# A change to a kernel

A Trainium2 kernel in raw Bass. Each change is traced through the code before it is run; then its result is given, and at the end why.

## The inputs

From the reference program:

~~~python
D_MODEL = 1024
BATCH = 1
SEQ = 1024
DEPTH = 2
DEC_BATCH = 8
DEC_SEQ = 8
PAST_LEN = 8192
PAGE_SIZE = 128
N_MIXERS = 2
N_ATT_LAYERS = (DEPTH + 1) // 2
N_DN_LAYERS = DEPTH // 2
EPS = 1e-6
N_HEADS = 8
HEAD_DIM = D_MODEL // N_HEADS
N_KV_HEADS = 2
GROUP = N_HEADS // N_KV_HEADS
ATT_WIDTH = N_HEADS * HEAD_DIM
IDX_HEADS = 8
IDX_DIM = 64
TOPK_MAX = 256
Q_BLOCK = 128
ATT_SIZES = (ATT_WIDTH, N_KV_HEADS * HEAD_DIM, N_KV_HEADS * HEAD_DIM, IDX_HEADS * IDX_DIM, IDX_DIM, IDX_HEADS, ATT_WIDTH)
ATT_IN = 2 * ATT_WIDTH + 2 * N_KV_HEADS * HEAD_DIM + IDX_HEADS * IDX_DIM + IDX_DIM + IDX_HEADS
DN_HEADS = 8
DN_DK = 128
DN_DV = 128
DN_WIDTH = DN_HEADS * DN_DV
CONV_W = 4
CONV_DIM = 2 * DN_HEADS * DN_DK + DN_WIDTH
CHUNK = 64
DN_IN = CONV_DIM + DN_WIDTH + 2 * DN_HEADS
kernel_name = 'dsa_gated_deltanet_hybrid_step'
_drawn_inputs = setup_inputs
def setup_inputs(seed: int = 0) -> dict:
    key = jax.random.key(seed)
    ks = jax.random.split(key, 24)
    n_pages = PAST_LEN // PAGE_SIZE
    n_pool = (5 * DEC_BATCH * n_pages) // 4
    def nrm(k, shape, scale=1.0):
        return scale * jax.random.normal(k, shape, jnp.float32)
    page_table = jax.random.permutation(ks[7], n_pool)[: DEC_BATCH * n_pages].reshape(DEC_BATCH, n_pages).astype(jnp.int32)
    dt = jnp.exp(jax.random.uniform(ks[20], (N_DN_LAYERS, DN_HEADS), jnp.float32, np.log(1e-3), np.log(1e-1)))
    return {
        'x_prompt': nrm(ks[0], (BATCH, SEQ, D_MODEL)),
        'x_sample': nrm(ks[1], (DEC_BATCH, DEC_SEQ, D_MODEL)),
        'cache_k': nrm(ks[2], (n_pool, PAGE_SIZE, N_ATT_LAYERS, N_KV_HEADS, HEAD_DIM)),
        'cache_v': nrm(ks[3], (n_pool, PAGE_SIZE, N_ATT_LAYERS, N_KV_HEADS, HEAD_DIM)),
        'cache_idx_k': nrm(ks[4], (n_pool, PAGE_SIZE, N_ATT_LAYERS, IDX_DIM)),
        'state_dn_S': nrm(ks[5], (DEC_BATCH, N_DN_LAYERS, DN_HEADS, DN_DK, DN_DV), 0.1),
        'state_dn_conv': nrm(ks[6], (DEC_BATCH, N_DN_LAYERS, CONV_W - 1, CONV_DIM)),
        'page_table': page_table,
        'att_norm': 1.0 + nrm(ks[8], (N_ATT_LAYERS, D_MODEL), 0.05),
        'att_w_in': nrm(ks[9], (N_ATT_LAYERS, D_MODEL, ATT_IN), D_MODEL ** -0.5),
        'att_q_gain': 1.0 + nrm(ks[10], (N_ATT_LAYERS, HEAD_DIM), 0.05),
        'att_k_gain': 1.0 + nrm(ks[11], (N_ATT_LAYERS, HEAD_DIM), 0.05),
        'att_ik_gain': 1.0 + nrm(ks[12], (N_ATT_LAYERS, IDX_DIM), 0.05),
        'att_w_out': nrm(ks[13], (N_ATT_LAYERS, ATT_WIDTH, D_MODEL), ATT_WIDTH ** -0.5),
        'dn_norm': 1.0 + nrm(ks[14], (N_DN_LAYERS, D_MODEL), 0.05),
        'dn_w_in': nrm(ks[15], (N_DN_LAYERS, D_MODEL, DN_IN), D_MODEL ** -0.5),
        'dn_conv_w': nrm(ks[16], (N_DN_LAYERS, CONV_W, CONV_DIM), CONV_W ** -0.5),
        'dn_A_log': jnp.log(jax.random.uniform(ks[17], (N_DN_LAYERS, DN_HEADS), jnp.float32, 1.0, 16.0)),
        'dn_dt_bias': dt + jnp.log(-jnp.expm1(-dt)),
        'dn_o_gain': 1.0 + nrm(ks[18], (N_DN_LAYERS, DN_DV), 0.05),
        'dn_w_out': nrm(ks[19], (N_DN_LAYERS, DN_WIDTH, D_MODEL), DN_WIDTH ** -0.5),
    }
def setup_inputs(seed=0):
    import zlib
    import numpy as np
    out = dict(_drawn_inputs(seed))
    spreads = {}
    factors = {'att_q_gain': 8.0}
    for name, (base, spread) in spreads.items():
        noise = np.random.default_rng([zlib.crc32(name.encode()), seed]).standard_normal(out[name].shape)
        drawn = base * np.exp(spread * noise) if base else spread * noise
        out[name] = __import__('jax').numpy.asarray(drawn.astype(out[name].dtype))
    for name, factor in factors.items():
        out[name] = (out[name] * factor).astype(out[name].dtype)
    return out
~~~

## The kernel

This version passes the check below. Parts that the changes do not touch are left out, as marked.

~~~python
from contextlib import ExitStack
import numpy as np
import concourse.bass as bass
from concourse import mybir
F32 = mybir.dt.float32
I32 = mybir.dt.int32
U32 = mybir.dt.uint32
ALU = mybir.AluOpType
ACT = mybir.ActivationFunctionType
AX = mybir.AxisListType
P = 128
DM = 1024
KT = DM // P
SEQ = 1024
NT = SEQ // P + 1
ROWS = NT * P
DB, DS = 8, 8
NS = DB * DS
# ... lines 19 to 22 left out
H, G, HD = 8, 2, 128
GRP = H // G
IH, ID = 8, 64
TOPK = 256
EPS = 1e-6
NB = SEQ // P
FREE = TOPK // P
KM = [P * i * (i + 1) // 2 for i in range(NB + 1)]
CONV = 3072
CW_TAPS = 4
BIG = 1e30
Q0, K0, V0 = 0, 1024, 1280
IQ0, IK0, IW0, G0 = 1536, 2048, 2112, 2120
# ... lines 36 to 42 stand in the diff
WR = 3
KEYS, RPG = 16, 8
# ... lines 45 to 61 left out
    def link(ins):
        n[0] += 1
        ins.then_inc(sem, 1)
        eng.wait_ge(sem, n[0])
# ... lines 66 to 113 left out
def index_project(nc, env):
    d, keep = env["dram"], env["keep"]
    NTRIO = NT // 3
    XR = 3
    NEW = DS // 2
    with ExitStack() as ctx:
        def sb(name, shape, dt=F32):
            return ctx.enter_context(nc.sbuf_tensor(name, shape, dt))
        def sem(name):
            return new_sem(nc, env, "ix_" + name)
        wq = sb("w_iq", [P, KT, IH * ID])
        wk = sb("w_ik", [P, KT, ID + IH])
        gx = sb("gx", [P, DM])
        gik = sb("gik", [P, ID])
        x = sb("x", [P, XR, DM])
        junk = sb("junk_x", [P, DM])
# ... lines 130 to 155 left out
        ident, xnT, ikT, iw_nat, key_mask = (keep[k] for k in ("ident", "xnT", "ikT", "iw_nat", "key_mask"))
        bd, wred, ikn, idx, kraw = (keep[k] for k in ("iq_blockdiag", "iw_reduce", "ik_new", "idx_page", "kraw"))
        x_in = [sem(f"x_in{i}") for i in range(XR)]
        wq_in, wk_in, const_in, gik_in, causal_in, pt_in = (sem(s) for s in ("wq_in", "wk_in", "const_in", "gik_in", "causal_in", "pt_in"))
        ssx_ok, rsx_ok, xn_ok, tp_done, tp_evac = (sem(s) for s in ("ssx_ok", "rsx_ok", "xn_ok", "tp_done", "tp_evac"))
# ... lines 161 to 165 left out
        iwl_out = env["stores"]["iwl_out"]
        k_in = env["k_in"]
        order = [e for r in range(NTRIO) for e in [("T", n) for n in range(3 * r, 3 * r + 3)] + [("I", n) for n in range(3 * r, 3 * r + 3)]]
        use, uses = {}, 0
# ... lines 170 to 178 left out
        def _(sp):
            def load(n):
                sp.dma_start(x[:, n % XR, :], d["x_all"][n * P:(n + 1) * P, :]).then_inc(x_in[n % XR], 16)
            def store(n):
                sp.wait_ge(ikk_ok, n + 1)
                sp.dma_start(d["ik_all"][n * P:n * P + rows(n).stop, :], ikk[rows(n), n % 2, 0, :]).then_inc(ik_out[n % 2], 16)
# ... lines 185 to 195 stand in the diff
                sp.dma_start(pti[:], d["page_table"].rearrange("b (g k) -> k (b g)", k=16)).then_inc(pt_in, 16)
            sp.dma_start(e16[:], d["c_e16"]).then_inc(pt_in, 16)
# ... lines 198 to 204 stand in the diff
                    sp.wait_ge(ik_taken, 1)
                    with nc.allow_non_contiguous_dma(reason="64 x 8 head weights"):
                        for b in range(DB):
                            sp.dma_start(d["iwl_d"][b].rearrange("h t -> t h"), iw_nat[b * DS:(b + 1) * DS, 0, :]).then_inc(iwl_out, 16)
                        sp.wait_ge(iwl_out, 16 * DB)
# ... lines 210 to 458 left out
def sample_scores(nc, env):
    d, keep = env["dram"], env["keep"]
# ... lines 461 to 463 left out
    with ExitStack() as ctx:
        def sb(name, shape, dt=F32):
            return ctx.enter_context(nc.sbuf_tensor(name, shape, dt))
        def sem(name):
            return new_sem(nc, env, name)
# ... lines 469 to 471 left out
        junk = sb("junk_topk_s", [P, 2 * 8 * P])
        tps = ctx.enter_context(nc.psum_tensor("tps", [P, 2, 4, P], F32))
# ... lines 474 to 476 left out
        ident, scores, bd, wred, ikn, kraw = (keep[k] for k in ("ident", "scores", "iq_blockdiag", "iw_reduce", "ik_new", "kraw"))
# ... lines 478 to 577 left out
def head_project(nc, env, between):
    d, keep = env["dram"], env["keep"]
    m, NC, ACC = NT, 5, 6
    QK = (H + G) * HD
    with ExitStack() as ctx:
        def sb(name, shape, dt=F32):
            return ctx.enter_context(nc.sbuf_tensor(name, shape, dt))
        def sem(name):
            return new_sem(nc, env, "hp_" + name)
# ... lines 587 to 594 left out
        junk = sb("junk_topk_h", [P, 2 * 8 * P])
        ssh = sb("ssh", [P, 2, H + G])
        msh = sb("msh", [P, 2, H + G])
        rsh = sb("rsh", [P, 2, H + G])
        mhalf = sb("mhalf_h", [P, H + G])
        tpb = ctx.enter_context(nc.psum_tensor("tpb", [P, 2, 4, P], F32))
        acc = ctx.enter_context(nc.psum_tensor("acc", [P, ACC, 512], F32))
        ident, xnT, wa, kT, kTn, v_nat = (keep[k] for k in ("ident", "xnT", "w_kvq", "kT", "kT_new", "v_nat"))
        wa_in, wb_in = env["wa_in"], [sem(f"wb_in{c}") for c in range(3)]
        const_in, gains_ok, pool_chain = sem("const_in"), sem("gains_ok"), sem("pool_chain")
        tp_done, tp_evac, mm_done, raw_ok, ssh_ok, rsh_ok, tanh_ok, acc_rd, nat_ok = (
            sem(s) for s in ("tp_done", "tp_evac", "mm_done", "raw_ok", "ssh_ok", "rsh_ok", "tanh_ok", "acc_rd", "nat_ok"))
# ... lines 607 to 700 left out
        def _(act):
            wv = d["att_w_in"].rearrange("l (k p) n -> p (l k) n", p=P)
# ... lines 703 to 809 left out
    keep = env["keep"]
# ... lines 811 to 813 left out
        link = state.setdefault("link", chain(dve, sem))
# ... lines 815 to 824 left out
def prompt_attend(nc, env, between):
    d, keep = env["dram"], env["keep"]
# ... lines 827 to 833 stand in the diff
            return ctx.enter_context(nc.sbuf_tensor(name, shape, dt))
        def sem(name):
            return new_sem(nc, env, name)
        q, gate, x, og = (keep["first_blk"][k] for k in ("q", "gate", "x", "og"))
# ... lines 838 to 840 left out
        rs = sb("rs_blk", [P, H])
        ri = sb("ri_blk", [P, H])
        pT = sb("pT_blk", [P, 2, NB, P])
# ... lines 844 to 850 stand in the diff
        gx_in = sem("gx_in")
        half_ok = sem("half_pa")
        once = env["stores"]["pa_once"]
# ... lines 854 to 856 left out
        y_ok = sem("y_ok")
        exp_ok = sem("p_ok")
        tp_done = sem("tpb_done")
        tp_evac = sem("tpb_evac")
        o_done = sem("ob_done")
        og_ok = sem("og_ok")
        y_out = [env["stores"][f"y1_out{u}"] for u in range(2)]
        dv = sem("dve_chain_pa")
        uses = [("l", 0), ("l", 1)]
        turns = []
        for s in range(NH + 1):
            i, h = divmod(s, H)
# ... lines 869 to 878 left out
        for t in turns:
            tp_at[t] = n
# ... lines 881 to 886 stand in the diff
        @block.sync
# ... lines 888 to 929 left out
        def _(pe):
# ... lines 931 to 945 left out
            def turn(t, src, count):
                for n in range(0, count, 4):
# ... lines 948 to 952 left out
                    ins.then_inc(tp_done, 1)
            def turn_probs(hc):
                pe.wait_ge(exp_ok, hc + 1)
                turn(("p", hc), lm[:, hc % LR, :], tiles(hc))
# ... lines 957 to 966 stand in the diff
                pe.wait_ge(og_ok, (i + 1) * H)
                turn(("og", i), og[:, i % 2, :], H)
            def out_proj(i):
                dst = claim(("y", i))
                pe.wait_ge(tp_evac, turned(("og", i)))
                if i == 0:
                    pe.wait_ge(once, 16)
# ... lines 974 to 994 left out
        def _(act):
            def exps(hc):
                h, w = hc % H, tiles(hc) * P
                act.wait_ge(lm_ok, hc + 1)
                act.activation(lm[:, hc % LR, 0:w], lm[:, hc % LR, 0:w], ACT.Exp, bias=nmx[:, h:h + 1],
                               accum_out=rs[:, h:h + 1]).then_inc(exp_ok, 1)
            def evac(t, count, dst):
                for n in range(0, count, 4):
                    b, m = tp_at[t] + n // 4, min(4, count - n)
                    act.wait_ge(tp_done, b + 1)
                    out, src = dst[:, n:n + m, :].rearrange("p a b -> p (a b)"), tpb[:, b % 2, 0:m, :].rearrange("p a b -> p (a b)")
                    ins = act.mul(out, src, 0.5) if t[0] == "og" else act.copy(out, src)
                    ins.then_inc(tp_evac, 1)
            def out_turned(i):
                if i >= 1:
                    act.wait_ge(ring_done, at["y", i - 1] + 1)
                evac(("og", i), H, ogT)
            exps(0)
            for hc in range(NH):
                i, h = divmod(hc, H)
                if hc + 1 < NH:
                    exps(hc + 1)
                if i == SQUARE_AT and h in (6, 7):
                    t = h - 6
                    act.wait_ge(x1_in[t], 16)
                    if t == 1:
                        act.wait_ge(ss_ok, 1)
                    act.activation(nxt[:, 2, :], nxt[:, t, :], ACT.Square, accum_out=ss[:, t, :]).then_inc(ss_ok, 1)
                if i >= 1 and h == OG_AT:
                    out_turned(i - 1)
                if hc >= 2:
                    act.wait_ge(o_done, hc - 1)
                evac(("p", hc), tiles(hc), pT[:, hc % 2, :, :])
            out_turned(NB - 1)
        @block.vector
        def _(dve):
            link = chain(dve, dv)
            def masked(hc):
                i, h = divmod(hc, H)
                w = tiles(hc) * P
                dve.wait_ge(ring_done, at["l", hc] + 1)
                if hc >= LR:
                    dve.wait_ge(tp_done, turned(("p", hc - LR)))
                link(dve.tensor_tensor_reduce(lm[:, hc % LR, 0:w], ring[:, at["l", hc] % 2, 0:w], key_mask[:, KM[i]:KM[i] + w],
                                              1.0, -3e38, ALU.add, ALU.max, mx[:, h:h + 1]))
                dve.tensor_scalar(nmx[:, h:h + 1], mx[:, h:h + 1], -1.0, None, ALU.mult).then_inc(lm_ok, 1)
            def normed(hc):
                i, h = divmod(hc, H)
                if h == 0:
                    dve.wait_ge(g_in[i % 2], 16 * (i // 2 + 1))
                    if i >= 2:
                        dve.wait_ge(tp_done, turned(("og", i - 2)))
# ... lines 1047 to 1053 stand in the diff
                dve.wait_ge(xb_in[i % 2], 16 * (i // 2 + 1))
                dve.wait_ge(ring_done, at["y", i] + 1)
                dve.tensor_tensor(xv, xv, ring[:, at["y", i] % 2, :], ALU.add).then_inc(y_ok, 1)
            def span(hc):
                i, h = divmod(hc, H)
                return 0.55 * (i + 1) + (14.0 if i >= 1 and h == Y_AT else 0.0)
            total, ahead = sum(span(hc) for hc in range(NH)), 0.0
            masked(0)
            masked(1)
            for hc in range(NH):
                i, h = divmod(hc, H)
                if hc + 2 < NH:
# ... lines 1066 to 1082 left out
        self.size, self.uses, self.at, self.turn, seen = size, uses, {}, {}, {}
# ... lines 1084 to 1096 left out
def dn_inputs(nc, env, between):
    d, keep = env["dram"], env["keep"]
    ident, xT = keep["ident"], keep["xT"]
    XR = 3
    CH = [(CONV, 512), (CONV + 512, 512), (CONV + 1024, 16)]
    with ExitStack() as ctx:
        def sb(name, shape, dt=F32):
            return ctx.enter_context(nc.sbuf_tensor(name, shape, dt))
        def sem(name):
            return new_sem(nc, env, name)
# ... lines 1107 to 1109 left out
        junk = sb("junk_dn", [P, DM])
        gx = ahead[:, 2, :]
        go = sb("gain_o", [P, HD])
        th = sb("tanh_z", [P, 2, DM])
        gz = sb("gz", [P, 2, DM])
        ss, rs = keep["dn_ss"], keep["dn_rs"]
# ... lines 1116 to 1118 left out
        acc = ctx.enter_context(nc.psum_tensor("acc_dn", [P, 6, 512], F32))
        ba, al, dtb, w_ch, cw_n = (keep[k] for k in ("ba", "a_log", "dt_bias", "w_ch", "conv_w_nat"))
        once = sem("dn_once")
        wz_in = [env["stores"]["wz_in0"], sem("wz_in1"), sem("wz_in2")]
        x_in = [env["stores"]["dx_in0"], env["stores"]["dx_in1"], sem("dx_in2")]
        ss_ok, rs_ok, xn_ok = (env["stores"][k] for k in ("dss_ok", "drs_ok", "dxn_ok"))
        tp_done, tp_evac = sem("dtp_done"), sem("dtp_evac")
        mm_done, th_ok, gz_ok, ba_ok, z_rd = sem("dmm_done"), sem("dth_ok"), sem("dgz_ok"), sem("dba_ok"), sem("dz_rd")
# ... lines 1127 to 1131 left out
        def _(sp):
            def rows(n):
                return slice((n + 1) * P, (n + 2) * P)
            def load(n):
                sp.dma_start(x[n % XR], d["y1_d"][rows(n), :]).then_inc(x_in[n % XR], 16)
# ... lines 1137 to 1247 left out
def conv_attend(nc, env, between):
    d, keep = env["dram"], env["keep"]
    ident, xT, kTn, cw, og = (keep[k] for k in ("ident", "xT", "kT_new", "conv_w", "og_s"))
    top_v, top_i = keep["top_v"], keep["top_i"]
    w, cw_n, ba, al, dtb = (keep[k] for k in ("w_ch", "conv_w_nat", "ba", "a_log", "dt_bias"))
# ... lines 1253 to 1273 left out
    with ExitStack() as ctx:
        def sb(name, shape, dt=F32):
            return ctx.enter_context(nc.sbuf_tensor(name, shape, dt))
        def sem(name):
            return new_sem(nc, env, name)
# ... lines 1279 to 1284 left out
        th = sb("th_ch", [P, SEQ])
# ... lines 1286 to 1288 left out
        ri = sb("rev_i", [NS, TOPK])
# ... lines 1290 to 1320 left out
        wo_in, ws_in = ([env["stores"][f"{k}{i}"] for i in range(2)] for k in ("wo_s_in", "ws_in"))
        xs_in, ys_done = env["stores"]["xs_in"], env["stores"]["ys_done"]
# ... lines 1323 to 1327 left out
        rs = sb("rs", [P, 1])
        pT = sb("pT", [P, 2, 3, P])
        acc, mm = keep["acc_ch"], env["mm_ch"]
# ... lines 1331 to 1336 left out
        cw_t, cw_ok, zero_ok, x_ok, tail_ok, tail_t, nb_ok, conv_ok, th_ok, silu_ok = (
# ... lines 1338 to 1341 left out
        sel_in, phys_ok, row_t, row_ok, mask_done, mask_ok = (sem("sel_" + s) for s in ("in", "phys_ok", "row_t", "row_ok", "mask_done", "mask_ok"))
# ... lines 1343 to 1351 left out
        def _(sp):
            wv = d["dn_w_in"].rearrange("l (k p) n -> p (l k) n", p=P)
            def load(c):
                sp.wait_ge(mm, 2 * (c - WR + 1))
                sp.dma_start(w[:, c % WR, :, :], wv[:, :, c * P:(c + 1) * P]).then_inc(w_in[c % WR], 16)
            sp.dma_start(off[:], d["c_parity"]).then_inc(sel_in, 16)
            for b in range(DB):
# ... lines 1359 to 1364 stand in the diff
            sp.dma_start(gnat[:], d["gate_d"][0:NS, :]).then_inc(loads, 16)
# ... lines 1366 to 1586 left out
        def _(dve):
# ... lines 1588 to 1712 left out
            for c in range(NCH):
# ... lines 1714 to 1731 left out
                    step_sizes()
# ... lines 1733 to 1738 stand in the diff
    NCH = CONV // P
# ... lines 1740 to 1745 left out
    with ExitStack() as ctx:
        def sb(name, shape, dt=F32):
            return ctx.enter_context(nc.sbuf_tensor(name, shape, dt))
        def sem(name):
            return new_sem(nc, env, "sm_" + name)
# ... lines 1751 to 1757 stand in the diff
        rs = sb("rs_s", [NS, 1])
        mhalf = sb("mhalf_s", [NS, 1])
        ba = sb("ba_s", [NS, 16])
        al = sb("a_log_s", [NS, H])
        dtb = sb("dt_bias_s", [NS, H])
# ... lines 1763 to 1768 left out
        nat = sb("rows_s", [NS, CONV])
        cb_n, junk = nat[0:NB3, :], nat[:, 0:DM]
        yp = keep["acc_ch"]
        tps = ctx.enter_context(nc.psum_tensor("tp_s", [P, 512], F32))
        bps = ctx.enter_context(nc.psum_tensor("ba_ps", [P, 512], F32))
        acc = ctx.enter_context(nc.psum_tensor("acc_s", [P, 2, 512], F32))
        cbp = ctx.enter_context(nc.psum_tensor("cb_ps", [P, 2, 512], F32))
        beta, g = keep["beta"], keep["g"]
# ... lines 1777 to 1784 stand in the diff
        ga, gb, ach, dch, pch = (sem(s) for s in ("ga", "gb", "act_chain", "dve_chain", "pool_chain"))
        nb_out, front_in, q1_in, gy1_in, ss_in = (env["stores"][k] for k in ("nbs_out", "front_in", "q1_in", "gy1_in", "ss_in"))
        block = ctx.enter_context(nc.Block())
# ... lines 1788 to 1793 stand in the diff
            for name in ("tri", "blk", "m1c", "m2c", "lev"):
                sp.dma_start(keep[name][:].rearrange("p a b -> p (a b)"), d[FRONT[name]]).then_inc(front_in, 16)
            for name in ("bsel", "i16", "b16"):
                sp.dma_start(keep[name][:], d[FRONT[name]]).then_inc(front_in, 16)
            sp.dma_start(keep["qkv_t1"][:], d["qkv_d"][:, :, P:2 * P].rearrange("c e t -> e c t")).then_inc(q1_in, 16)
            for b, half in enumerate((keep["w_out_s"][:].rearrange("p a (b v) -> p (a b) v", v=HD), keep["S_s"][:])):
                sp.dma_start(half, d["state_dn_S"].rearrange("b l h e v -> e (b l h) v")[:, 4 * b * H:4 * (b + 1) * H, :]).then_inc(ss_in, 16)
            sp.dma_start(keep["gz_t1"][:], d["z_d"][P:2 * P, :]).then_inc(gy1_in, 16)
            sp.dma_start(keep["y_t1"][:], d["y1_d"][P:2 * P, :]).then_inc(gy1_in, 16)
# ... lines 1803 to 1807 left out
        def _(pool):
            link = chain(pool, pch)
            link(pool.memset(mhalf[:], -0.5))
            link(pool.memset(th[NS:, :], 0.0))
            link(pool.memset(keep["qkv_t0"][:, :, NS:], 0.0))
            link(pool.memset(beta[NS:, 0, :], 0.0))
            pool.memset(g[NS:, 0, :], 0.0).then_inc(pad_ok, 1)
# ... lines 1815 to 1822 stand in the diff
            spread = keep["home"][:].rearrange("p (h b w t) -> p h b w t", h=H, b=DB, w=2)
            for b in range(DB):
# ... lines 1825 to 1844 stand in the diff
                if u >= 2:
                    pe.wait_ge(row_ok, u - 1)
                for k in range(KT):
                    ins = pe.matmul(acc[0:NS, u % 2, :], xT[:, k, :], w[:, u % 2, k, :], start=(k == 0), stop=(k == KT - 1))
                ins.then_inc(mm, 1)
            def turn(u):
                pe.wait_ge(row_ok, u + 1)
# ... lines 1852 to 1858 left out
            def gates(c):
# ... lines 1860 to 1866 stand in the diff
                ins.then_inc(z_done, 1)
# ... lines 1868 to 1873 left out
            gates(0)
# ... lines 1875 to 1898 stand in the diff
            def squash(n):
                act.wait_ge(conv_ok, n + 1)
                act.activation(thc[:, n * CG:(n + 1) * CG, :], y[:, n * CG:(n + 1) * CG, :], ACT.Tanh).then_inc(tanh_ok, 1)
# ... lines 1902 to 1908 left out
            row(5)
# ... lines 1910 to 1916 stand in the diff
            act.activation(beta[0:NS, 0, :], ba[:, 0:H], ACT.Exp, scale=-1.0).then_inc(ga, 1)
            act.activation(al[:], al[:], ACT.Exp)
# ... lines 1919 to 1937 stand in the diff
                cs = slice(n * CG, (n + 1) * CG)
# ... lines 1939 to 1974 left out
def dn_scan(nc, env):
    d, keep = env["dram"], env["keep"]
    ident, beta, g = keep["ident"], keep["beta"], keep["g"]
    HG = H // 2
    BS = 16
    with ExitStack() as ctx:
        def sb(name, shape, dt=F32):
            return ctx.enter_context(nc.sbuf_tensor(name, shape, dt))
        def sem(name):
            return new_sem(nc, env, "sc_" + name)
        wo = keep["home"][:].rearrange("p (h n) -> p h n", h=H)
        S = sb("S_p", [P, H, HD])
# ... lines 1987 to 1997 left out
        T = sb("T", [P, H, P])
# ... lines 1999 to 2030 left out
        first_tg = ogT
# ... lines 2032 to 2038 stand in the diff
        fa, fb = sem("PA_filled"), sem("PB_filled")
        a_dve, a_act = sem("PA_read_dve"), sem("PA_read_act")
        b_dve, b_act = sem("PB_read_dve"), sem("PB_read_act")
# ... lines 2042 to 2045 left out
        sq_ok, ssr_ok, rso_ok, og_ok, kdm_ok, gsel_ok, s_zero = (
            sem(s) for s in ("sq_ok", "ssr_ok", "rso_ok", "og_ok", "kdm_ok", "gsel_ok", "s_zero"))
        st = [env["stores"][f"y2_out{u}"] for u in range(2)]
        s_out = env["stores"]["s_out"]
# ... lines 2050 to 2095 left out
        ra, rb = Ring(4, ua), Ring(4, ub)
# ... lines 2097 to 2155 left out
        def _(sp):
# ... lines 2157 to 2177 left out
            for n in range(NT):
# ... lines 2179 to 2187 left out
                if n == 0:
                    sp.wait_ge(b_dve, rb.turn["Sn", 0, DB - 1, 1])
                    for b in range(2):
                        sp.dma_start(d["S_s"].rearrange("b h e v -> e (b h) v")[:, 4 * b * H:4 * (b + 1) * H, :], Ss[b]).then_inc(s_out, 16)
                if n >= 1:
                    store_y(n - 1)
                if n + 2 < NT:
                    sp.wait_ge(og_ok, n + 1)
                    load_gz(n + 2)
# ... lines 2197 to 2204 stand in the diff
        @block.tensor
        def _(pe):
            def norm_in(n):
                p = n % 2
                if n == 1:
                    pe.wait_ge(q1_in, 16)
# ... lines 2211 to 2327 left out
            def update(n):
# ... lines 2329 to 2347 left out
                else:
                    for r in range(2):
                        rb.claim(pe, ("Sn", n, r))
                        for h in range(HG):
                            hh = HG * r + h
                            ins = pe.matmul(b4(("Sn", n, r))[:, h, :], kd[:, p, hh, :], u[:, hh, :], start=True, stop=True)
                        ins.then_inc(fb, 1)
# ... lines 2355 to 2361 stand in the diff
            def output(n, r):
                c = rb.claim(pe, ("y", n, r))
                if n == 0:
                    pe.wait_ge(wo_in, 16)
                pe.wait_ge(b_act, rb.turn["oT", n, 1])
# ... lines 2367 to 2371 left out
        def _(act):
# ... lines 2373 to 2453 left out
            def turned(n):
                for r in range(2):
                    act.wait_ge(fb, rb.filled(("oT", n, r)))
                    act.copy(ogT[:, hs(r), :], b4(("oT", n, r))).then_inc(b_act, 1)
# ... lines 2458 to 2519 left out
        def _(dve):
# ... lines 2521 to 2615 left out
            def update(n):
                p = n % 2
                for r in range(2):
# ... lines 2619 to 2621 left out
                    else:
                        dve.wait_ge(b_act, rb.turn["qS", n, r])
                    dve.tensor_tensor(o[:, hs(r), :], b4(("oi", n, r)), qs[:, hs(r), :], ALU.add).then_inc(b_dve, 1)
                if n == 0:
                    for b in range(DB):
                        for r in range(2):
                            dve.wait_ge(fb, rb.filled(("Sn", n, b, r)))
                            for h in range(HG):
# ... lines 2630 to 2636 stand in the diff
                            hh = HG * r + h
                            ins = dve.scalar_tensor_tensor(S[:, hh, :], S[:, hh, :], ex[:, p, 1, hh:hh + 1], b4(("Sn", n, r))[:, h, :], ALU.mult, ALU.add)
                        ins.then_inc(b_dve, 1)
# ... lines 2640 to 2644 left out
            def gated(n):
                p = n % 2
                dve.wait_ge(rso_ok, n + 1)
                if n == 1:
                    dve.wait_ge(gy1_in, 32)
# ... lines 2650 to 2657 stand in the diff
                    dve.wait_ge(gy1_in, 32)
                if n >= 2:
                    dve.wait_ge(y_in[p], loads(n))
                dve.wait_ge(fb, rb.filled(("y", n, r)))
                v = y[p][:, r * 512:(r + 1) * 512]
                dve.tensor_tensor(v, v, PB[:, rb.slot(("y", n, r)), :], ALU.add).then_inc(b_dve, 1)
# ... lines 2664 to 2687 left out
        return np.stack([f(m) for m in same], 1).reshape(P, 2 * P)
# ... lines 2689 to 2697 left out
def build(nc, d):
    with ExitStack() as ctx:
        def sb(name, shape, dt=F32, c=ctx):
# ... lines 2701 to 2707 stand in the diff
        for name, shape, dt in (("top_v", [P, TOPK], F32), ("top_i", [P, TOPK], U32), ("og_s", [P, H, NS], F32), ("kT_new", [P, G, NS], F32),
                                ("xnT", [P, KT, NS + SEQ], F32)):
            keep[name] = late.enter_context(nc.sbuf_tensor(name, shape, dt, side="right"))
        keep["xT"] = keep["xnT"][:, :, NS:]
        late_rows = ctx.enter_context(ExitStack())
        keep["scores"] = late_rows.enter_context(nc.sbuf_tensor("scores", [P, PAST // 2 + DS // 2], F32, side="right"))
        with ExitStack() as att:
# ... lines 2715 to 2721 left out
            extract = extraction(env, stores["extract"])
            with ExitStack() as index:
# ... lines 2724 to 2728 left out
                keep["w_kvq"] = early.enter_context(nc.sbuf_tensor("w_kvq", [P, KT, 1024], F32, side="right"))
# ... lines 2730 to 2738 left out
            for name, shape in (("dn_ahead", [P, 3, DM]), ("w_z0", [P, KT, 512]), ("dn_ss", [P, 2, 1]), ("dn_rs", [P, 2, 1])):
                keep[name] = ahead_rows.enter_context(nc.sbuf_tensor(name, shape, F32, side="right"))
            prompt_attend(nc, env, extract)
        clear_sems(nc, env)
# ... lines 2743 to 2749 stand in the diff
        with ExitStack() as both:
            for name, shape in (("ba", [P, NB, 16]), ("a_log", [P, H]), ("dt_bias", [P, H]), ("w_ch", [P, WR, KT, P]), ("conv_w_nat", [CW_TAPS * CONV // P, P])):
                keep[name] = sb(name, shape, F32, both)
# ... lines 2753 to 2759 left out
        for name, shape in (("qkv_t0", [P, 3 * H, P]), ("gz_t0", [P, DM]), ("qkv_t1", [P, 3 * H, P]), ("gz_t1", [P, DM]), ("y_t1", [P, DM]),
                            ("S_s", [P, DB // 2 * H, HD]), ("tri", [P, 2, P]), ("blk", [P, 2, P]), ("m1c", [P, 2, P]),
                            ("m2c", [P, 2, P]), ("lev", [P, 7, P]), ("bsel", [P, DB]), ("i16", [H * NB, 256]), ("b16", [P, P])):
# ... lines 2763 to 2766 left out
def kernel(**inputs):
# ... lines 2768 to 2771 left out
    a = {k: np.ascontiguousarray(v) for k, v in inputs.items()}
    x_all = np.zeros((ROWS, DM), np.float32)
    x_all[0:NS] = a["x_sample"].reshape(NS, DM)
# ... lines 2775 to 2780 stand in the diff
        d[name] = nc.dram_tensor(f"in_{name}", v.shape, mybir.dt.from_np(v.dtype), kind="ExternalInput").ap()
    scratch = {"qT_d": (ROWS, DM), "iqT_d": (ROWS, IH * ID), "gate_d": (ROWS, DM), "iwl_d": (DB, IH, DS),
               "y1_d": (ROWS, DM), "z_d": (ROWS, DM), "qkv_d": (3 * H, P, ROWS),
# ... lines 2784 to 2786 left out
    for name, shape in scratch.items():
        d[name] = nc.dram_tensor(name, shape, F32, kind="Internal").ap()
    for name, shape in outs.items():
# ... lines 2790 to 2798 left out
~~~

## The check

Each version is built for the chip and then run in the instruction-level simulator with its race detector on. The run must end, and the outputs must be finite and agree with the reference within bounds. A version can fail by a data race, a semaphore race, a deadlock, NaN or inf, wrong values, a read of memory that it has not written, or a refusal by the build. The simulator fills memory that was never written with NaN and refuses most reads of bytes that still belong to an earlier tile.

## Change 1, to the kernel above

~~~diff
--- before.py
+++ after.py
@@ -36,7 +36,7 @@
 ATT_IN = 3144
 PAIRS = ((2, 3), (4, 5), (6, 7))
 UNITS = 34
-TOPK_IN = {"index": (0, 4), "index_late": (4, 15), "sample_scores": (15, 77), "heads": (77, 90), "heads_late": (90, 102)}
+TOPK_IN = {"index": (0, 4), "index_late": (4, 15), "sample_scores": (15, 76), "heads": (76, 90), "heads_late": (90, 102)}
 NX = 3 * TOPK // 8
 NX_P, NX_B = 38, 75
 NX_C = 0
@@ -185,11 +185,13 @@
             wv = d["att_w_in"].rearrange("l (k p) n -> p (l k) n", p=P)
             load(0)
             sp.dma_start(ident[:], d["c_ident"]).then_inc(const_in, 16)
-            sp.dma_start(gx[:], d["att_norm"][0:1, :].partition_broadcast(P)).then_inc(const_in, 16)
+            sp.dma_start(gx[:], d["att_norm_rows"]).then_inc(const_in, 16)
             load(1)
             load(2)
+            sp.dma_start(wk[:], wv[:, :, IK0:G0]).then_inc(wk_in, 16)
             sp.dma_start(gik[:], d["att_ik_gain"][0:1, :].partition_broadcast(P)).then_inc(gik_in, 16)
-            sp.dma_start(wk[:], wv[:, :, IK0:G0]).then_inc(wk_in, 16)
+            sp.wait_ge(tp_done, use["T", 0] + 2)
+            load(XR)
             sp.dma_start(wq[:], wv[:, :, IQ0:IK0]).then_inc(wq_in, 16)
             sp.dma_start(causal[:], d["c_causal"]).then_inc(causal_in, 16)
             with nc.allow_non_contiguous_dma(reason="512 page ids"):
@@ -198,7 +200,7 @@
             sp.dma_start(j8[:], d["c_j8"]).then_inc(pt_in, 16)
             sp.dma_start(delta16[:], d["c_delta16"]).then_inc(pt_in, 16)
             for n in range(NT):
-                if n + XR < NT:
+                if 1 <= n < NT - XR:
                     sp.wait_ge(tp_done, use["T", n] + 2)
                     load(n + XR)
                 if n == 2:
@@ -827,7 +829,8 @@
     ident, kT, v_nat, key_mask, wo = (keep[k] for k in ("ident", "kT", "v_nat", "key_mask", "wo"))
     NH = NB * H
     LR = 3
-    OG_AT, Y_AT, RES_AT = 2, 3, 4
+    OG_AT, Y_AT, RES_AT = 3, 4, 5
+    OR = 4
     SQUARE_AT, NORM_AT = 3, 6
     with ExitStack() as ctx:
         def sb(name, shape, dt=F32):
@@ -844,7 +847,7 @@
         ogT = sb("ogT_blk", [P, H, P])
         ring = ctx.enter_context(nc.psum_tensor("ring", [P, 2, SEQ], F32))
         tpb = ctx.enter_context(nc.psum_tensor("tp_blk", [P, 2, 4, P], F32))
-        ops = ctx.enter_context(nc.psum_tensor("o_blk", [P, 2, 512], F32))
+        o_blk = ctx.enter_context(nc.psum_tensor("o_blk", [P, 2, 512], F32))
         nxt, ss, rss = keep["dn_ahead"], keep["dn_ss"], keep["dn_rs"]
         mhalf = sb("mhalf_pa", [P, 1])
         x1_in, ss_ok, rs_ok, xn_ok = [env["stores"]["dx_in0"], env["stores"]["dx_in1"]], *(env["stores"][k] for k in ("dss_ok", "drs_ok", "dxn_ok"))
@@ -881,6 +884,8 @@
             n += 2 if t[0] == "og" else (t[1] // H + 4) // 4
         def tiles(hc):
             return hc // H + 1
+        def head_out(hc):
+            return o_blk[:, hc % 2, hc // 2 % 2 * 256:hc // 2 % 2 * 256 + HD]
         def turned(t):
             return tp_at[t] + (2 if t[0] == "og" else (tiles(t[1]) + 3) // 4)
         block = ctx.enter_context(nc.Block())
@@ -957,10 +962,10 @@
             def weigh(hc):
                 g = hc % H // GRP
                 pe.wait_ge(tp_evac, turned(("p", hc)))
-                if hc >= 2:
-                    pe.wait_ge(og_ok, hc - 1)
+                if hc >= OR:
+                    pe.wait_ge(og_ok, hc - OR + 1)
                 for k in range(tiles(hc)):
-                    ins = pe.matmul(ops[:, hc % 2, 0:HD], pT[:, hc % 2, k, :], v_nat[:, k + 1, g * HD:(g + 1) * HD],
+                    ins = pe.matmul(head_out(hc), pT[:, hc % 2, k, :], v_nat[:, k + 1, g * HD:(g + 1) * HD],
                                     start=(k == 0), stop=(k == tiles(hc) - 1))
                 ins.then_inc(o_done, 1)
             def turn_out(i):
@@ -1047,7 +1052,7 @@
                 dve.wait_ge(exp_ok, hc + 1)
                 link(dve.reciprocal(ri[:, h:h + 1], rs[:, h:h + 1]))
                 dve.wait_ge(o_done, hc + 1)
-                dve.scalar_tensor_tensor(og[:, i % 2, h * HD:(h + 1) * HD], ops[:, hc % 2, 0:HD], ri[:, h:h + 1],
+                dve.scalar_tensor_tensor(og[:, i % 2, h * HD:(h + 1) * HD], head_out(hc), ri[:, h:h + 1],
                                          gate[:, i % 2, h * HD:(h + 1) * HD], ALU.mult, ALU.mult).then_inc(og_ok, 1)
             def residual(i):
                 xv = x[:, i % 2, :]
@@ -1359,6 +1364,7 @@
                 for u in range(2):
                     sp.dma_start(pti[u * NS + b * DS:u * NS + (b + 1) * DS, :],
                                  d["page_table"][b:b + 1, u * NPG // 2:(u + 1) * NPG // 2].partition_broadcast(DS)).then_inc(sel_in, 16)
+            sp.dma_start(keep["dn_gain"][:], d["dn_norm_cols"]).then_inc(env["stores"]["dg_in"], 16)
             sp.dma_start(eq[:].rearrange("p a b -> p (a b)"), d["c_expand_q"]).then_inc(sel_in, 16)
             sp.dma_start(cmn[:], d["c_new_allowed"]).then_inc(sel_in, 16)
             sp.dma_start(qs[:], d["qT_d"][0:P, :].rearrange("p (a b) -> p a b", a=H)[:, :, 0:NS]).then_inc(loads, 16)
@@ -1733,6 +1739,11 @@
                 if c == GATES_AT + 1:
                     decays()
             gated_conv(NCH - 1)
+            dve.wait_ge(xs_in, 16)
+            for c in range(2):
+                v = keep["y_t0"][0:NS, c * 512:(c + 1) * 512]
+                dve.wait_ge(ys_done, c + 1)
+                link(dve.tensor_tensor(v, v, acc[0:NS, c, :], ALU.add))
 def dn_sample(nc, env):
     d, keep = env["dram"], env["keep"]
     ident, cw = keep["ident"], keep["conv_w"]
@@ -1751,7 +1762,6 @@
         wz = sb("w_z_s", [P, KT, 1040])
         w = keep["home"][:].rearrange("p (a k n) -> p a k n", a=2, k=KT)
         x, th = keep["y_t0"], keep["gz_t0"]
-        gx = sb("gain_dn_s", [NS, DM])
         go = sb("gain_o_s", [NS, HD])
         xT = sb("xT_s", [P, KT, NS])
         ss = sb("ss_s", [NS, 1])
@@ -1777,8 +1787,8 @@
         once = sem("once")
         wz_in, cb_in = sem("wz_in"), sem("cb_in")
         w_in = [env["stores"]["ws_in0"], env["stores"]["ws_in1"]]
-        xs_in, ys_done = env["stores"]["xs_in"], env["stores"]["ys_done"]
-        y_ok, ss_ok, rs_ok, xn_ok, tp_done, xT_ok = (sem(s) for s in ("y_ok", "ss_ok", "rs_ok", "xn_ok", "tp_done", "xT_ok"))
+        rsh = sb("rs_half_s", [NS, 1])
+        ss_ok, rs_ok, go_ok, tp_done, xT_ok = (sem(s) for s in ("ss_ok", "rs_ok", "go_ok", "tp_done", "xT_ok"))
         z_done, ba_done, th_ok, z_rd, gz_ok, ba_ok = (sem(s) for s in ("z_done", "ba_done", "th_ok", "z_rd", "gz_ok", "ba_ok"))
         cb_done, cb_ok, mm, x_ok, conv_ok, tanh_ok, silu_ok = (sem(s) for s in ("cb_done", "cb_ok", "mm", "x_ok", "conv_ok", "tanh_ok", "silu_ok"))
         row_ok, tr_done, pad_ok = (sem(s) for s in ("row_ok", "tr_done", "pad_ok"))
@@ -1788,6 +1798,12 @@
         wv = d["dn_w_in"].rearrange("l (k p) n -> p (l k) n", p=P)
         @block.sync
         def _(sp):
+            sp.wait_ge(ss_ok, 1)
+            sp.dma_start(cb_n, d["state_dn_conv"].rearrange("b l i n -> (b l i) n")).then_inc(cb_in, 16)
+            sp.dma_start(go[:], d["dn_o_gain"][0:1, :].partition_broadcast(NS)).then_inc(once, 16)
+            sp.dma_start(al[:], d["dn_A_log"][0:1, :].partition_broadcast(NS)).then_inc(once, 16)
+            sp.dma_start(dtb[:], d["dn_dt_bias"][0:1, :].partition_broadcast(NS)).then_inc(once, 16)
+            sp.dma_start(wz[:], wv[:, :, CONV:CONV + 1040]).then_inc(wz_in, 16)
             for n in range(2, CONV // 512):
                 sp.wait_ge(mm, n - 1)
                 sp.dma_start(w[:, n % 2, :, :], wv[:, :, n * 512:(n + 1) * 512]).then_inc(w_in[n % 2], 16)
@@ -1815,8 +1831,8 @@
             pool.wait_ge(ss_ok, 1)
             link(pool.tensor_scalar(ss[:], ss[:], 1.0 / DM, EPS, ALU.mult, ALU.add))
             pool.tensor_tensor(rs[:], ss[:], mhalf[:], ALU.pow).then_inc(rs_ok, 1)
-            pool.wait_ge(once, 64)
-            link(pool.tensor_scalar(go[:], go[:], 0.5, None, ALU.mult))
+            pool.wait_ge(rs_ok, 1)
+            pool.tensor_scalar(rsh[:], rs[:], 0.5, None, ALU.mult).then_inc(rs_ok, 1)
             pool.wait_ge(mm, NR)
             link(pool.memset(keep["home"][:], 0.0))
             pool.wait_ge(silu_ok, 2)
@@ -1825,20 +1841,20 @@
                 t = slice(b * DS, (b + 1) * DS)
                 for w, first in ((0, H), (1, 0)):
                     link(pool.tensor_copy(spread[:, :, b, w, t], y[:, first:first + H, t]))
+            pool.wait_ge(go_ok, 1)
             for c in range(2):
                 v = th[0:NS, c * 512:(c + 1) * 512].rearrange("p (h e) -> p h e", h=H // 2)
                 pool.wait_ge(z_rd, c + 1)
                 pool.tensor_tensor(v, v, go[:].unsqueeze(1).broadcast_to([NS, H // 2, HD]), ALU.mult).then_inc(gz_ok, 1)
         @block.tensor
         def _(pe):
+            for k in range(KT):
+                ins = pe.transpose(tps[:, k * NS:(k + 1) * NS], x[0:NS, k * P:(k + 1) * P], ident[0:NS, 0:NS])
+            ins.then_inc(tp_done, 1)
             pe.wait_ge(cb_in, 16)
             for c in range(NCH):
                 ins = pe.transpose(cbp[:, c // 16, (c % 16) * NB3:(c % 16 + 1) * NB3], cb_n[:, c * P:(c + 1) * P], ident[0:NB3, 0:NB3])
             ins.then_inc(cb_done, 1)
-            pe.wait_ge(xn_ok, 1)
-            for k in range(KT):
-                ins = pe.transpose(tps[:, k * NS:(k + 1) * NS], junk[:, k * P:(k + 1) * P], ident[0:NS, 0:NS])
-            ins.then_inc(tp_done, 1)
             pe.wait_ge(xT_ok, 1)
             def project(u):
                 pe.wait_ge(w_in[u % 2], 16 * (u // 2 + 1))
@@ -1860,7 +1876,6 @@
                 a, n = CH[c]
                 if c == 2:
                     pe.wait_ge(wz_in, 16)
-                    pe.wait_ge(y_ok, 1)
                 dst = yp[0:NS, c, :] if c < 2 else bps[0:NS, 0:16]
                 for k in range(KT):
                     ins = pe.matmul(dst, xT[:, k, :], wz[:, k, a - CONV:a - CONV + n], start=(k == 0), stop=(k == KT - 1))
@@ -1875,24 +1890,16 @@
             gates(1)
         @block.scalar
         def _(act):
-            act.dma_start(cb_n[:], d["state_dn_conv"].rearrange("b l i n -> (b l i) n")).then_inc(cb_in, 16)
-            act.dma_start(gx[:], d["dn_norm"][0:1, :].partition_broadcast(NS)).then_inc(once, 16)
-            act.dma_start(go[:], d["dn_o_gain"][0:1, :].partition_broadcast(NS)).then_inc(once, 16)
-            act.dma_start(al[:], d["dn_A_log"][0:1, :].partition_broadcast(NS)).then_inc(once, 16)
-            act.dma_start(dtb[:], d["dn_dt_bias"][0:1, :].partition_broadcast(NS)).then_inc(once, 16)
-            act.dma_start(wz[:], wv[:, :, CONV:CONV + 1040]).then_inc(wz_in, 16)
+            act.activation(junk, x[0:NS, :], ACT.Square, accum_out=ss[:]).then_inc(ss_ok, 1)
             act.wait_ge(cb_done, 1)
             for u in range(2):
                 c0, c1 = 16 * u, min(NCH, 16 * u + 16)
                 ins = act.copy(xp[:, c0:c1, :, 0:3], cbp[:, u, 0:(c1 - c0) * NB3].rearrange("p (c b i) -> p c b i", b=DB, i=3))
             ins.then_inc(cb_ok, 1)
-            act.wait_ge(y_ok, 1)
-            act.activation(junk[:], x[0:NS, :], ACT.Square, accum_out=ss[:]).then_inc(ss_ok, 1)
-            act.wait_ge(tp_done, 1)
-            act.copy(xT[:].rearrange("p a b -> p (a b)"), tps[:]).then_inc(xT_ok, 1)
+            act.wait_ge(rs_ok, 2)
             def row(u):
                 act.wait_ge(mm, u + 1)
-                act.copy(nat[:, u * 512:(u + 1) * 512], acc[0:NS, u % 2, :]).then_inc(row_ok, 1)
+                act.mul(nat[:, u * 512:(u + 1) * 512], acc[0:NS, u % 2, :], rs[:]).then_inc(row_ok, 1)
             def columns(n):
                 act.wait_ge(tr_done, n + 1)
                 act.copy(xp[:, n * CG:(n + 1) * CG, :, 3:], cbp[:, n % 2, :].rearrange("p (c b t) -> p c b t", b=DB, t=DS)).then_inc(x_ok, 1)
@@ -1910,7 +1917,7 @@
             squash(0)
             columns(2)
             act.wait_ge(z_done, 1)
-            act.copy(ba[:], bps[0:NS, 0:16]).then_inc(ba_ok, 1)
+            act.mul(ba[:], bps[0:NS, 0:16], rs[:]).then_inc(ba_ok, 1)
             squash(1)
             squash(2)
             act.wait_ge(gb, 1)
@@ -1919,19 +1926,18 @@
             act.activation(t2[:], t2[:], ACT.Exp, scale=-1.0).then_inc(ach, 1)
             for c in range(2):
                 act.wait_ge(z_done, c + 2)
-                act.activation(th[0:NS, c * 512:(c + 1) * 512], yp[0:NS, c, :], ACT.Tanh, scale=0.5).then_inc(th_ok, 1)
+                act.activation(th[0:NS, c * 512:(c + 1) * 512], yp[0:NS, c, :], ACT.Tanh, scale=rsh[:]).then_inc(th_ok, 1)
             act.wait_ge(ach, 1)
             act.activation(t2[:], t2[:], ACT.Ln, bias=1.0).then_inc(ga, 1)
         @block.vector
         def _(dve):
             link = chain(dve, dch)
-            dve.wait_ge(ys_done, 2)
-            dve.wait_ge(xs_in, 16)
-            dve.tensor_tensor(x[0:NS, :], x[0:NS, :], yp[0:NS, :, :].rearrange("p a b -> p (a b)"), ALU.add).then_inc(y_ok, 1)
-            dve.wait_ge(once, 64)
-            dve.wait_ge(rs_ok, 1)
-            dve.wait_ge(y_ok, 1)
-            dve.scalar_tensor_tensor(junk[:], x[0:NS, :], rs[:], gx[:], ALU.mult, ALU.mult).then_inc(xn_ok, 1)
+            dve.wait_ge(env["stores"]["dg_in"], 16)
+            dve.wait_ge(tp_done, 1)
+            dve.tensor_tensor(xT[:], tps[:].rearrange("p (k t) -> p k t", k=KT), keep["dn_gain"][:].unsqueeze(2).broadcast_to([P, KT, NS]), ALU.mult).then_inc(xT_ok, 1)
+            dve.wait_ge(once, 48)
+            dve.wait_ge(rs_ok, 2)
+            dve.tensor_scalar(go[:], go[:], rsh[:], None, ALU.mult).then_inc(go_ok, 1)
             def conv(n):
                 dve.wait_ge(x_ok, n + 1)
                 dve.wait_ge(cb_ok, 1)
@@ -2032,7 +2038,7 @@
         kdm = [sb("k_masked", [P, H, P]), Y]
         PA = ctx.enter_context(nc.psum_tensor("PA", [P, 4, 512], F32))
         PB = ctx.enter_context(nc.psum_tensor("PB", [P, 4, 512], F32))
-        wo_in, qs_ok = sem("wo_in"), sem("qs_ok")
+        wo_in, qs_ok, half_ok = sem("wo_in"), sem("qs_ok"), sem("half_ok")
         front_in, q1_in, gy1_in, ss_in = (env["stores"][k] for k in ("front_in", "q1_in", "gy1_in", "ss_in"))
         in_ = [sem("in0"), sem("in1")]
         gz_in, y_in = [sem("gz_in0"), sem("gz_in1")], [sem("y_in0"), sem("y_in1")]
@@ -2197,8 +2203,9 @@
                 if n >= 1 and n + 1 < NT:
                     sp.wait_ge(st[(n - 1) % 2], 16 * ((n - 1) // 2 + 1))
                     load_y(n + 1)
+            sp.wait_ge(b_dve, rb.turn["Sn", NT - 1, 1])
+            sp.dma_start(d["S_p"].rearrange("h e v -> e h v"), S[:]).then_inc(s_out, 16)
             store_y(NT - 1)
-            sp.dma_start(d["S_p"].rearrange("h e v -> e h v"), S[:]).then_inc(s_out, 16)
             sp.wait_ge(s_out, 48)
             sp.wait_ge(st[0], 16 * 5)
             sp.wait_ge(st[1], 16 * 4)
@@ -2355,7 +2362,7 @@
             def turned(n):
                 for r in range(2):
                     rb.claim(pe, ("oT", n, r))
-                    pe.wait_ge(og_ok, n + 1)
+                    pe.wait_ge(og_ok if r else half_ok, n + 1)
                     for h in range(HG):
                         ins = pe.transpose(b4(("oT", n, r))[:, h, :], o[:, HG * r + h, :], ident[:])
                     ins.then_inc(fb, 1)
@@ -2630,7 +2637,11 @@
                                 hh = HG * r + h
                                 ins = dve.scalar_tensor_tensor(state(b, hh), state(b, hh), eglS[:, b, hh:hh + 1], b4(("Sn", n, b, r))[:, h, :], ALU.mult, ALU.add)
                             ins.then_inc(b_dve, 1)
-                else:
+                elif n < NT - 1:
+                    states(n)
+            def states(n):
+                p = n % 2
+                if True:
                     for r in range(2):
                         dve.wait_ge(fb, rb.filled(("Sn", n, r)))
                         for h in range(HG):
@@ -2650,8 +2661,12 @@
                 if n >= 2:
                     dve.wait_ge(gz_in[p], loads(n))
                 for h in range(H):
+                    if h == HG:
+                        ins.then_inc(half_ok, 1)
                     ins = dve.scalar_tensor_tensor(o[:, h, :], o[:, h, :], rso[:, h:h + 1], gz[p][:, h * HD:(h + 1) * HD], ALU.mult, ALU.mult)
                 ins.then_inc(og_ok, 1)
+                if n == NT - 1:
+                    states(n)
             def output(n, r):
                 p = n % 2
                 if n == 1:
@@ -2701,7 +2716,7 @@
             return c.enter_context(nc.sbuf_tensor(name, shape, dt))
         keep = {"ident": sb("ident", [P, P]), "beta": sb("beta", [P, NT, H]), "g": sb("g", [P, NT, H])}
         stores = {k: ctx.enter_context(nc.semaphore(k)) for k in (
-            "st0", "st1", "ik_out0", "ik_out1", "iwl_out", "pa_once", "wz_in0", "dx_in0", "dx_in1", "dss_ok", "drs_ok", "dxn_ok", "wo_s_in0", "wo_s_in1", "xs_in", "ws_in0", "ws_in1", "ys_done", "front_in", "q1_in", "gy1_in", "ss_in", "nbs_out", "extract", "y1_out0", "y1_out1", "z_out0", "z_out1",
+            "st0", "st1", "ik_out0", "ik_out1", "iwl_out", "pa_once", "wz_in0", "dx_in0", "dx_in1", "dss_ok", "drs_ok", "dxn_ok", "wo_s_in0", "wo_s_in1", "xs_in", "dg_in", "ws_in0", "ws_in1", "ys_done", "front_in", "q1_in", "gy1_in", "ss_in", "nbs_out", "extract", "y1_out0", "y1_out1", "z_out0", "z_out1",
             "qkv_out0", "qkv_out1", "qkv_out2", "qkv_out3", "qkv_out4", "qkv_out5", "nb_out", "y2_out0", "y2_out1", "s_out")}
         env = {"dram": d, "keep": keep, "stores": stores, "sems": []}
         late = ctx.enter_context(ExitStack())
@@ -2743,7 +2758,7 @@
         env["w_ch_in"] = [new_sem(nc, env, f"w_ch_in{i}") for i in range(WR)]
         env["cw_in"], env["mm_ch"] = new_sem(nc, env, "cw_in"), new_sem(nc, env, "ch_mm")
         sampled = ctx.enter_context(ExitStack())
-        for name, shape in (("w_out_s", [P, H, 512]), ("home", [P, H * DM]), ("y_t0", [P, DM]), ("conv_w", [P, 4 * CONV // P])):
+        for name, shape in (("w_out_s", [P, H, 512]), ("home", [P, H * DM]), ("y_t0", [P, DM]), ("conv_w", [P, 4 * CONV // P]), ("dn_gain", [P, KT])):
             keep[name] = sampled.enter_context(nc.sbuf_tensor(name, shape, F32))
         ch_psum = ctx.enter_context(ExitStack())
         keep["acc_ch"] = ch_psum.enter_context(nc.psum_tensor("acc_ch", [P, 2, 512], F32))
@@ -2775,6 +2790,8 @@
     x_all[P:] = a["x_prompt"].reshape(SEQ, DM)
     ins = {k: v for k, v in a.items() if k not in ("x_sample", "x_prompt")}
     ins["x_all"] = x_all
+    ins["att_norm_rows"] = np.ascontiguousarray(np.broadcast_to(a["att_norm"].reshape(1, DM), (P, DM)))
+    ins["dn_norm_cols"] = np.ascontiguousarray(a["dn_norm"].reshape(KT, P).T)
     ins.update(constants())
     for name, v in ins.items():
         arrays[f"in_{name}"] = v
~~~

### Trace

1. Hunks in order.
- TOPK_IN: the sample_scores/heads boundary moves from 77 to 76.
- index_project SP: gx comes from `att_norm_rows`, wk goes before gik, `load(XR)` is hoisted above wq, and the loop guard becomes `1 <= n < NT - XR`.
- prompt_attend: OG_AT, Y_AT and RES_AT each rise by one. `ops` becomes `o_blk`, four slots in two banks through `head_out`, with wait depth OR = 4.
- conv_attend: SP loads `dn_gain` (dg_in); DVE ends by adding acc into y_t0.
- dn_sample: gx, y_ok and xn_ok go. New are rsh, go_ok, loads on SP, raw transposes, and the gain applied on eviction with rs applied after projection.
- dn_scan: half_ok, `states` split out, last states after `gated`, S_p store moved.
- build/kernel: semaphore dg_in, tensor dn_gain [128, 8], two host inputs.

2. TOPK_IN. The ranges (15,76) and (76,90) still tile 0..102. The step bodies are left out; the step moves one phase later, and both phases have a junk of [P, 2048].

3. Index loads. NT = 9, XR = 3. Old loads were n + 3 for n = 0..5. New: load(3) before wq, then n = 1..5 give 4..8, so every row loads once. Slot 0 is still guarded by `tp_done >= use["T", 0] + 2`. Could the hoisted wait starve T0 of wq, causal or page ids? `order` starts T0, T1, T2, and x, ident, gx, wk and gik are all issued before the wait. Whether an engine waits earlier on pt_in or causal_in stands in left-out lines. No cycle is shown.
`att_norm_rows` is the [128, 1024] broadcast, entered in `ins` before the DRAM loop; const_in still gets 16 for it.

4. Head slots. hc = 0 gives bank 0 col 0; 1 gives bank 1 col 0; 2 gives bank 0 col 256; 3 gives bank 1 col 256; 4 is back at bank 0 col 0. weigh(4) waits og_ok >= 1, so head 0 is read: bytes are safe. The `start=True` of weigh(2) clears bank 0's written bits, but group 0 was finished earlier on in-order PE, so its data stay.

5. Bank sharing: can weigh(hc) write bank hc % 2 while DVE reads head hc-2 there? The old wait hc-1 excluded it; the new one does not. Look at other edges. weigh(hc) needs `tp_evac` for ("p", hc). ACT issues `exps(hc + 1)` before `evac(("p", hc))`, and exps(hc+1) waits lm_ok >= hc + 2, that is masked(hc+1). The DVE loop tests `if hc + 2 < NH:` near its start, so masked(hc+1) appears to belong to iteration hc-1, after normed(hc-2) on the strict FIFO queue. At hc = 10, weigh(10) follows exps(11), masked(11), normed(8). The read is therefore behind it, provided the left-out lines keep that order.

6. Last trips. At hc = 62, exps(63) needs masked(63), in iteration 61, after normed(60): held. At hc = 63 there is no exps(64). weigh(63) needs exps(63) and evac(("p", 63)), the latter with `o_done >= 62`; og_ok >= 60 covers only head 59. normed(61) reads bank 1 col 0 and weigh(63) writes bank 1 col 256, with no printed edge between them. The Trainium skill's PSUM page says that a TensorE write and a VectorE read of one bank and quadrant collide even at disjoint columns. In time, normed(61) becomes ready at o_done 62, while weigh(63) also needs two four-tile evacuations on ACT issued after that same count, each over 500 ns, and PE also has weigh(62). The DVE read is 128 columns. It would have to be delayed by an extraction step; that pacing is left out. The bytes are disjoint, so this stays a possible fault at one trip.

7. Turn constants. The three AT values keep their spacing. out_proj(i-1) at head 4 still follows the turn at head 3, and the residual at head 5 follows the y claim. og slot i % 2 is reused at block i+2 after turned(("og", i)). The ring claims are left out, but they keep their relative offsets.

8. conv_attend tail. Who writes y_t0? The xs_in DMA, waited at 16. `acc` there is `keep["acc_ch"]`, the same two banks dn_sample read as yp. ys_done >= 1, then 2, release bank 0, then 1; whether PE increments it once per bank is left out. Each add has one PSUM operand and is linked, so both finish before the block ends. DVE has nothing after this, so no PE wait depends on something behind it.

9. dn_gain. `dn_norm.reshape(8,128).T` puts gain[k*128+p] at [p, k], matching xT[p, k, t]. One DMA gives 16 on dg_in, and DVE waits for 16. The added 32 bytes replace a 4 KiB gx in the next phase; no total can be formed.

10. dn_sample start. ACT Square reads y_t0, writes nat[:, 0:1024], and increments ss_ok. SP waits ss_ok before loading cb_n into the same nat rows, so the overwrite is ordered. PE transposes x at once: 8 × 64 columns fill one tps bank. DVE waits dg_in and tp_done, then multiplies one PSUM input by an SBUF broadcast: legal. PE's project waits xT_ok. nat is rewritten by row(0) after ACT's cb_done wait, so cb_n has been read.

11. rs_ok and once. Pool writes rs (count 1), waits, then rsh (count 2). ACT and DVE wait for 2. `once` now has three DMAs = 48, waited by DVE. ACT's use of al comes after gb; no gb increment is in the pool lines, which are all printed, and the left-out DVE tail follows the 48 wait. No printed wait for 64 remains. Cycle check: ss_ok needs only x; rs_ok needs ss_ok; cb_in needs ss_ok; go_ok needs once and rs_ok. It has no loop.

12. Algebra. (gain·x) W scaled by rs per token row equals the old product. ba and nat get rs. tanh takes scale rsh = rs/2. The gate uses raw z, so go·rsh supplies the missing rs and 0.5 exactly once. Pool waits go_ok before using go. Partitions 0:64 are tokens in each case, and rs and rsh are [64, 1] scalars on ScalarE, whose scale may be a per-partition pointer.

13. y_ok removed at gates: yp is overwritten by gates(0), and its last reader is now in the previous block, linked. That wait has lost its purpose.

14. dn_scan half_ok. At h = 4 `ins` is head 3, so half_ok means heads 0..3 are done. Half r = 0 transposes o[:, 0:4] while DVE writes heads 4..7: disjoint SBUF. half_ok reaches n+1 once per n.

15. Last states. For n = 1..7 `states` runs in update; for n = 8, after gated. Printed b_dve increments for n = 8 run oi0, oi1, Sn0, Sn1, y0, y1; gated adds none, so turn numbers hold. gated needs rso from o, not S, so nothing waits in a circle. S_p is stored after `rb.turn["Sn", 8, 1]`, and s_out still totals 48. The left-out lines after the old update body cannot be judged.

16. Weighing. No certain fault appears. The riskiest new access is weigh writing a bank DVE may still read. exps(hc+1) → masked(hc+1) closes it for hc up to 62, while hc = 63 rests on timing. If the version fails, a bank conflict there is the likeliest way; the forecast is a pass with that reserve.

Verdict before the run: it passes the check (chance of passing: 66 in 100).

### Result

The version failed with a data race.

~~~text
PsumBankConflict: PSUM bank conflict (core 0): DVE READ(o_blk) and the earlier PE WRITE(o_blk) both use PSUM bank 6, partitions 0-31, and nothing orders them: the earlier instruction is PE instruction #1193 and engine DVE is only synchronized with PE instructions through #1188.
Prior Instruction I-4789 :  PE Matmult wait:S[tpb_evac]>=3 out=[dt.float32@o_blk_set+256:[[1024, 128], [1, 128]]] in=[dt.float32@v_nat_set+256:[[2304, 128], [1, 128]], dt.float32@pT_blk_set:[[2048, 128], [1, 128]]] start_tensor_calc=True stop_tensor_calc=True tile_size=(128, 128) tile_position=(0, 0)  update:S[ob_done]++1
Current Instruction I-6477 : DVE TensorScalarPtr wait:S[ob_done]>=1 out=[dt.float32@w_kvq_set+6144:[[8192, 128], [1, 128]]] in=[dt.float32@o_blk_set:[[1024, 128], [1, 128]], dt.float32@ri_blk_set:[[8, 128], [1, 1]], dt.float32@w_kvq_set+2048:[[8192, 128], [1, 128]]] op0=AluOpType.mult reverse0=False op1=AluOpType.mult reverse1=False apply_transpose=False is_tensor_scalar_addr=False is_scalar_tensor_tensor=True is_tensor_tensor_scan=False negate_second_output=False  update:S[og_ok]++1
~~~

## Trying a fix

Steps 5 and 6 found the hazard, but step 5's exclusion up to hc = 62 fails already at hc = 2: the Matmult at `o_blk` +256, `tpb_evac`>=3, is weigh(2), and the DVE read with `ob_done`>=1 is normed(0). In the old kernel weigh(2) waited og_ok >= 1. With `OR = 4` it waits for no read at all, and masked(3) likely stands ahead of normed(0) in the left-out loop. A repair can put normed(hc-2) before weigh(hc).

~~~diff
--- before.py
+++ after.py
@@ -831,5 +831,5 @@
     LR = 3
     OG_AT, Y_AT, RES_AT = 3, 4, 5
-    OR = 4
+    OR = 2
     SQUARE_AT, NORM_AT = 3, 6
     with ExitStack() as ctx:
~~~

With `OR = 2`, weigh(hc) waits og_ok >= hc-1, so head hc-2 has been read before its bank is written again; heads hc-1 and hc lie apart by bank. The four column places, the shifted turns and the other hunks stay. A wait on normed(hc-2) against the later `OG_AT`, `Y_AT`, `RES_AT` shows no printed cycle. The larger risk is a second fault in the later phases, not reached so far, such as dn_sample or dn_scan. Chance of passing: 80 in 100.

The patched version passed the check.

The pass confirms that the one-line patch closes the bank conflict, and that the later phases hold in the same run; the patched version was not run on a chip. It cures the fault by restoring the old wait `og_ok >= hc - 1`. Given up is the reuse distance of four heads: the four column places stay, but no longer let `weigh` run further ahead. That `masked(3)` stands before `normed(0)` rests on left-out lines; the message agrees with it, since it puts `weigh(2)`, which needs `masked(3)`, earlier than the read of `normed(0)`.

## Why change 1 failed

The deciding rule is on the Trainium skill's PSUM page: two engines on one bank and quadrant must be ordered, whatever the columns. Before the change, `pe.wait_ge(og_ok, hc - 1)` did that for every pair of heads that shares a bank. By that page an overlap on a chip raises `PSUM_COLLISION` and mostly spoils the read, so harm is possible there; whether these two accesses overlap in time on a chip was not run.

The trace in hindsight. Step 5 asked the right question and closed it wrongly: "masked(hc+1) appears to belong to iteration hc-1, after normed(hc-2)". The printed lines do not show where `normed` is called, so the order was assumed. The ACT half is right: `evac(("p", 2))` follows `exps(3)`, which needs `masked(3)`.

With the printed `og_ok` wait skipped for `weigh(2)`, all that was left was DVE's program order, which is not printed, so the question had to stay open for every trip that returns to a bank. The middle trip hc = 10 was tried, and hc = 2, the first reuse of a bank, was not, though the same assumption would have closed it too.

Step 6 repeats the assumption for hc = 62, then finds the missing edge at hc = 63 and lets timing outweigh it; step 16 keeps only that trip. In the patched version `weigh(63)` waits og_ok >= 62, so `normed(61)` comes before it and that pair is ordered too.

To carry over. When a change packs more slots into a PSUM bank and relaxes the reuse wait to the slot count, check the wait per bank and quadrant, beginning with the first trip that returns to a bank. Count only edges that printed waits and printed program order give.
